# Attention output product split into two schedule steps, with reordered first projection pieces and earlier square sums on the tensor engine

A Trainium2 kernel in raw Bass, reviewed for correctness before it was run.

## The reference

~~~python
import math
import jax, jax.numpy as jnp
from jax import lax
import numpy as np
D_MODEL = 1024
BATCH = 1
SEQ = 512
DEPTH = 2
N_A_LAYERS = DEPTH // 2
N_B_LAYERS = DEPTH - N_A_LAYERS
CONV_WIDTH = 31
D_FF = 2816
FFN_CONV_WIDTH = 3
N_HEADS = 8
HEAD_DIM = 64
V_DIM = 2 * HEAD_DIM
Q_BLOCK = 128
EPS = 1e-6
NEG_INF = -1e30
kernel_name = "yoco_conformer_diffattn_convffn"
def lambda_init_fn(layer_idx):
    return 0.8 - 0.6 * math.exp(-0.3 * layer_idx)
def rms_norm(x, g):
    xf = x.astype(jnp.float32)
    y = xf * lax.rsqrt(jnp.mean(xf * xf, axis=-1, keepdims=True) + EPS)
    return (y * g.astype(jnp.float32)).astype(x.dtype)
def layer_norm(x, g, b):
    xf = x.astype(jnp.float32)
    mu = jnp.mean(xf, axis=-1, keepdims=True)
    xc = xf - mu
    y = xc * lax.rsqrt(jnp.mean(xc * xc, axis=-1, keepdims=True) + EPS)
    return (y * g.astype(jnp.float32) + b.astype(jnp.float32)).astype(x.dtype)
def causal_depthwise_conv(u, w, b):
    width, c = w.shape
    y = lax.conv_general_dilated(
        u, w.reshape(width, 1, c).astype(u.dtype), window_strides=(1,),
        padding=[(width - 1, 0)], dimension_numbers=('NWC', 'WIO', 'NWC'),
        feature_group_count=c)
    return y + b.astype(u.dtype)
def conformer_conv_module(x, norm_g, pw1_w, pw1_b, dw_w, dw_b, ln_g, ln_b, pw2_w, pw2_b):
    h = rms_norm(x, norm_g)
    u = h @ pw1_w + pw1_b
    u = u[..., :D_MODEL] * jax.nn.sigmoid(u[..., D_MODEL:])
    u = causal_depthwise_conv(u, dw_w, dw_b)
    u = jax.nn.silu(layer_norm(u, ln_g, ln_b))
    return x + u @ pw2_w + pw2_b
def conv_ffn(x, norm_g, w_in, dw_w, dw_b, w_out):
    h = rms_norm(x, norm_g)
    u = causal_depthwise_conv(h @ w_in, dw_w, dw_b)
    gate, up = u[..., :D_FF], u[..., D_FF:]
    return x + (jax.nn.silu(gate) * up) @ w_out
def diff_attention(q, k, v, lam):
    b, s = q.shape[0], q.shape[1]
    nb = s // Q_BLOCK
    scale = HEAD_DIM ** -0.5
    q_blocks = jnp.moveaxis(q.reshape(b, nb, Q_BLOCK, N_HEADS, 2, HEAD_DIM), 1, 0)
    key_pos = jnp.arange(s)
    vf = v.astype(jnp.float32)
    def one_block(args):
        qb, start = args
        scores = jnp.einsum('bqhcd,bkhcd->bhcqk', qb, k,
                            preferred_element_type=jnp.float32) * scale
        q_pos = start + jnp.arange(Q_BLOCK)
        causal = key_pos[None, :] <= q_pos[:, None]
        probs = jax.nn.softmax(jnp.where(causal, scores, NEG_INF), axis=-1)
        diff = probs[:, :, 0] - lam * probs[:, :, 1]
        return jnp.einsum('bhqk,bkhe->bqhe', diff, vf)
    out = lax.map(one_block, (q_blocks, jnp.arange(nb) * Q_BLOCK))
    return jnp.moveaxis(out, 0, 1).reshape(b, s, N_HEADS, V_DIM)
def setup_inputs(seed: int = 0) -> dict:
    key = jax.random.key(seed)
    ks = iter(jax.random.split(key, 40))
    def nrm(shape, scale):
        return jax.random.normal(next(ks), shape, jnp.float32) * scale
    def gain(shape):
        return 1.0 + 0.05 * jax.random.normal(next(ks), shape, jnp.float32)
    na, nbl, d = N_A_LAYERS, N_B_LAYERS, D_MODEL
    qk_width = N_HEADS * 2 * HEAD_DIM
    v_width = N_HEADS * V_DIM
    return {
        "x": nrm((BATCH, SEQ, d), 1.0),
        "conv_norm_g": gain((na, d)),
        "conv_pw1_w": nrm((na, d, 2 * d), d ** -0.5),
        "conv_pw1_b": nrm((na, 2 * d), 0.02),
        "conv_dw_w": nrm((na, CONV_WIDTH, d), CONV_WIDTH ** -0.5),
        "conv_dw_b": nrm((na, d), 0.02),
        "conv_ln_g": gain((na, d)),
        "conv_ln_b": nrm((na, d), 0.02),
        "conv_pw2_w": nrm((na, d, d), d ** -0.5),
        "conv_pw2_b": nrm((na, d), 0.02),
        "kv_norm_g": gain((d,)),
        "w_k": nrm((d, qk_width), d ** -0.5),
        "w_v": nrm((d, v_width), d ** -0.5),
        "k_norm_g": gain((HEAD_DIM,)),
        "attn_norm_g": gain((nbl, d)),
        "w_q": nrm((nbl, d, qk_width), d ** -0.5),
        "q_norm_g": gain((nbl, HEAD_DIM)),
        "lambda_q1": nrm((nbl, HEAD_DIM), 0.1),
        "lambda_k1": nrm((nbl, HEAD_DIM), 0.1),
        "lambda_q2": nrm((nbl, HEAD_DIM), 0.1),
        "lambda_k2": nrm((nbl, HEAD_DIM), 0.1),
        "subln_g": gain((nbl, V_DIM)),
        "w_o": nrm((nbl, v_width, d), v_width ** -0.5),
        "ffn_norm_g": gain((DEPTH, d)),
        "ffn_w_in": nrm((DEPTH, d, 2 * D_FF), d ** -0.5),
        "ffn_dw_w": nrm((DEPTH, FFN_CONV_WIDTH, 2 * D_FF), FFN_CONV_WIDTH ** -0.5),
        "ffn_dw_b": nrm((DEPTH, 2 * D_FF), 0.02),
        "ffn_w_out": nrm((DEPTH, D_FF, d), D_FF ** -0.5),
    }
def reference(x, conv_norm_g, conv_pw1_w, conv_pw1_b, conv_dw_w, conv_dw_b, conv_ln_g, conv_ln_b,
              conv_pw2_w, conv_pw2_b, kv_norm_g, w_k, w_v, k_norm_g, attn_norm_g, w_q, q_norm_g,
              lambda_q1, lambda_k1, lambda_q2, lambda_k2, subln_g, w_o, ffn_norm_g, ffn_w_in,
              ffn_dw_w, ffn_dw_b, ffn_w_out):
    b, s, _ = x.shape
    for layer in range(DEPTH):
        if layer < N_A_LAYERS:
            i = layer
            x = conformer_conv_module(x, conv_norm_g[i], conv_pw1_w[i], conv_pw1_b[i], conv_dw_w[i],
                                      conv_dw_b[i], conv_ln_g[i], conv_ln_b[i], conv_pw2_w[i],
                                      conv_pw2_b[i])
        else:
            j = layer - N_A_LAYERS
            if j == 0:
                hk = rms_norm(x, kv_norm_g)
                k_sh = rms_norm((hk @ w_k).reshape(b, s, N_HEADS, 2, HEAD_DIM), k_norm_g)
                v_sh = (hk @ w_v).reshape(b, s, N_HEADS, V_DIM)
            lam_init = lambda_init_fn(layer)
            lam = (jnp.exp(jnp.sum(lambda_q1[j].astype(jnp.float32) * lambda_k1[j].astype(jnp.float32)))
                   - jnp.exp(jnp.sum(lambda_q2[j].astype(jnp.float32) * lambda_k2[j].astype(jnp.float32)))
                   + lam_init)
            h = rms_norm(x, attn_norm_g[j])
            q = rms_norm((h @ w_q[j]).reshape(b, s, N_HEADS, 2, HEAD_DIM), q_norm_g[j])
            o = diff_attention(q, k_sh, v_sh, lam)
            o = rms_norm(o, subln_g[j]) * (1.0 - lam_init)
            x = x + (o.reshape(b, s, N_HEADS * V_DIM) @ w_o[j].astype(jnp.float32)).astype(x.dtype)
        x = conv_ffn(x, ffn_norm_g[layer], ffn_w_in[layer], ffn_dw_w[layer], ffn_dw_b[layer],
                     ffn_w_out[layer])
    return x
_drawn_inputs = setup_inputs
def setup_inputs(seed=0):
    import zlib
    import numpy as np
    out = dict(_drawn_inputs(seed))
    spreads = {}
    factors = {'conv_ln_b': 2.674,
     'k_norm_g': 3.409,
     'attn_norm_g': 3.393,
     'q_norm_g': 2.799,
     'lambda_k1': 4.885,
     'lambda_q2': 5.458,
     'lambda_k2': 8.0,
     'ffn_dw_b': 2.812}
    for name, (base, spread) in spreads.items():
        noise = np.random.default_rng([zlib.crc32(name.encode()), seed]).standard_normal(out[name].shape)
        drawn = base * np.exp(spread * noise) if base else spread * noise
        out[name] = __import__('jax').numpy.asarray(drawn.astype(out[name].dtype))
    for name, factor in factors.items():
        out[name] = (out[name] * factor).astype(out[name].dtype)
    return out
~~~

## The kernel before

This version passed the check below.

Parts that the change does not touch are left out, as marked.

~~~python
import math
from contextlib import ExitStack, contextmanager
import numpy as np
import concourse.bass as bass
from concourse import mybir
F32 = mybir.dt.float32
F32R = mybir.dt.float32r
BF16 = mybir.dt.bfloat16
ALU = mybir.AluOpType
ACT = mybir.ActivationFunctionType
AX_X = mybir.AxisListType.X
P = 128
D = 1024
SEQ = 512
KT = D // P
TB = SEQ // P
TAPS = 31
D_FF = 2816
FT = D_FF // P
FTAPS = 3
HEADS = 8
HD = 64
VD = 2 * HD
EPS = 1e-6
NEG = -1e30
LAM_INIT = 0.8 - 0.6 * math.exp(-0.3)
RING = 2
SLOT = KT * 2 * P
TILE0 = 2
GROUPS = HEADS // 2
CHUNKS = [KT, KT, FT - 2 * KT]
DVE_TILES = [0, 1, 2, 3]
PE_TILES = [4, 5, 6, 7]
PHASES = 2
FIRST_PARAMS = 3 * KT
WARM = 14
OFFSETS = (TAPS + 1) // PHASES
BAND = (TAPS + 2) * HD
HALF_SEQ = SEQ // PHASES
PHASE_COLS = HALF_SEQ + OFFSETS - 1
BANDS = PHASES * len(PE_TILES)
PARAM_WIDTHS = [
    ("conv_norm_g", KT), ("pw1_b", 2 * KT), ("dw_w", KT * TAPS), ("dw_b", KT), ("ln_g", KT), ("ln_b", KT),
    ("pw2_b", KT), ("kv_norm_g", KT), ("attn_norm_g", KT), ("ffn_norm_g", 2 * KT), ("ffn_dw_w", 2 * 2 * FT * FTAPS),
    ("ffn_dw_b", 2 * 2 * FT), ("k_norm_g", 1), ("q_norm_g", 1), ("subln_g", 1),
]
PARAM_AT = {}
N_PARAMS = 0
for _name, _width in PARAM_WIDTHS:
    PARAM_AT[_name] = N_PARAMS
    N_PARAMS += _width
def unit_plan():
    first, widths = {}, []
    def phase(name, count, width=SLOT):
        first[name] = len(widths)
        widths.extend([width] * count)
    def ffn(layer):
        for c, tiles in enumerate(CHUNKS):
            phase(("in", layer, c), tiles)
            phase(("out", layer, c), KT // 2, tiles * 2 * P)
    phase("pw1", KT)
    phase("pw2", KT // 2)
    ffn(0)
    phase("kqv", GROUPS * 3)
    phase("wo", KT // 2)
    ffn(1)
    starts = [sum(widths[:n]) for n in range(len(widths) + 1)]
    return first, widths, starts
FIRST, WIDTHS, STARTS = unit_plan()
UNITS = len(WIDTHS)
SETS = [[3], [2, 0], [1]]
ORDER = [b for blocks in SETS for b in blocks]
PLACE = {b: ORDER.index(b) for b in ORDER}
SET_OF = {b: n for n, blocks in enumerate(SETS) for b in blocks}
COLUMN = {3: 0, 2: 0, 0: 3 * P, 1: 0}
TRI = {b: b * (b + 1) // 2 * P for b in ORDER}
def component(h, n, c):
    return 8 * h + 2 * PLACE[SETS[n][0]] + (c + 1) * len(SETS[n])
SLOTS = [["turn K"], [], ["turn C"], ["turn Q"], ["output"], ["score A"], ["norm output"], ["score B"],
         [], ["turn A", "turn output"], ["score C"], ["turn B"]]
LATE = ("turn C", "output", "norm output", "turn output")
LEAD = 20
WO_PAIRS = [2, 3, 0, 1]
PART = 5
HELD = 6
FILL = {q: [("part",) + divmod(n, PART) for n in (2 * q, 2 * q + 1)] for q in range(10)}
for n in range(4 * HELD):
    FILL.setdefault(10 + 10 * n // (4 * HELD), []).append(("held",) + divmod(n, HELD))
FILL.update({LEAD + 1: [("held", 0, 6), ("held", 1, 6)], LEAD + 2: [("held", 2, 6), ("held", 3, 6)],
             LEAD + 3: [("last", m, k) for m in range(3) for k in (PART, PART + 1)]})
PART_ADDED = {3: 0, 5: 1, 8: 2, 10: 3}
LETTER = {"A": 0, "B": 1, "C": 2}
def attention_schedule(dense, step):
    for i in range(LEAD + 24 * GROUPS):
        dense(*(divmod(i, 24) if i < 24 * GROUPS else (GROUPS, i - 24 * GROUPS)))
        if i >= LEAD:
            h, slot = divmod(i - LEAD, 12)
            for name in SLOTS[slot]:
                if name not in LATE:
                    step(h, name)
                elif h:
                    step(h - 1, name)
    for n, name in enumerate(LATE):
        step(HEADS - 1, name)
        dense(GROUPS, LEAD + n)
class Own:
    def __init__(self, engine, semaphore):
        self.engine, self.semaphore, self.base, self.count = engine, semaphore, 0, 0
    def mark(self, instruction):
        instruction.then_inc(self.semaphore, 1)
        self.count += 1
        return self.count
    def wait(self, count):
        self.engine.wait_ge(self.semaphore, self.base + count)
    @contextmanager
    def loop(self, times, each):
        before = self.base + self.count
        with self.engine.Fori(0, times) as i:
            self.base, self.count = before + each * i, 0
            yield i
            assert self.count == each, (self.count, each)
        self.base, self.count = before + each * times, 0
def trunk(nc, x_t, stream, params, lambdas, out_t):
    with ExitStack() as ctx:
        def sb(name, shape, dtype=F32):
            return ctx.enter_context(nc.sbuf_tensor(name, shape, dtype))
        def sem(name):
            return ctx.enter_context(nc.semaphore(name))
        HOME = 2048
        top = -(-nc.sbuf_base // HOME) * HOME
        def put(name, at, shape, dtype=F32):
            size = 2 if dtype == BF16 else 4
            end = at + -(-math.prod(shape[1:]) * size // 64) * 64
            return nc.alloc_sbuf_tensor_at(name, shape, dtype, offset=at)[(slice(None),) * len(shape)], end
        x, at = put("x", top, [P, KT, SEQ])
        xg_hi, at = put("xg_hi", at, [P, KT, SEQ], F32R)
# ... lines 137 to 166 left out
        o_scale = small[:, 52:56]
        half = small[:, 56:57]
        dw_b_sum = small[:, 57:58]
        dw_b_mean = small[:, 58:59]
# ... lines 171 to 176 left out
        UP = SEQ + FTAPS - 1
        ffn_u, at = put("ffn_u", own_area, [P, 4, UP])
        ffn_t, at = put("ffn_t", at, [P, 4, SEQ])
        CP = SEQ + TAPS - 1
# ... lines 181 to 191 left out
        lam_prod, at = put("lam_prod", at, [P, 2, HD])
        v_both, at = put("v_both", area, [P, 2, 2, TB, 2 * VD], F32R)
        v_hi, v_lo = v_both[:, 0], v_both[:, 1]
        k_sb, at = put("k_sb", at, [P, 2, TB, 2 * P])
        q_sb, at = put("q_sb", at, [P, 2, TB, 2 * P])
        kq_sq, at = put("kq_sq", at, [P, TB, 2 * P])
        kT_hi, at = put("kT_hi", at, [P, SEQ], F32R)
        kT_lo, at = put("kT_lo", at, [P, SEQ], F32R)
        qT_hi, at = put("qT_hi", at, [P, SEQ], F32R)
        qT_lo, at = put("qT_lo", at, [P, SEQ], F32R)
        dT_hi, at = put("dT_hi", at, [P, 10 * P], F32R)
        dT_lo, at = put("dT_lo", at, [P, 10 * P], F32R)
        prob, at = put("prob", at, [P, 2, 2, SEQ])
        o_sb, at = put("o_sb", at, [P, TB, VD])
        bank = [ctx.enter_context(nc.psum_tensor(f"bank{n}", [P, SEQ], F32)) for n in range(8)]
        CONV = (4, 5, 6)
        BIAS = 3
        VAR = 0
        band = nc.dram_tensor("band", (len(PE_TILES), P, BAND), F32, kind="Internal").ap()
        NORM = 7
        WO_LAST = (4, 5, 6, 2)
        OUT = (7, 7, 6, 6)
# ... lines 214 to 277 left out
        turned_hi = sem("turned_hi")
        turned_lo = sem("turned_lo")
        s_done = sem("s_done")
        m_done = sem("m_done")
# ... lines 282 to 284 left out
        dT_h = sem("dT_h")
        dT_l = sem("dT_l")
        o_done = sem("o_done")
        o_added = sem("o_added")
        o_squared = sem("o_squared")
# ... lines 290 to 304 left out
        XG = {"conv": 0, "ffn0": KT, "kqv": 2 * KT, "ffn1": 3 * KT}
        SQ = XG
# ... lines 307 to 314 left out
        def _(sp):
# ... lines 316 to 332 left out
            def scatter(pair):
                sp.wait_ge(band_zero[pair], 32)
                for i in (2 * pair, 2 * pair + 1):
                    for h in range(2):
                        sp.dma_start(bass.AP(band.tensor, (i * P + h * HD) * BAND + HD, [[BAND + 1, HD], [HD, TAPS]]),
                                     bass.AP(params.tensor, h * HD * N_PARAMS + PARAM_AT["dw_w"] + PE_TILES[i] * TAPS,
                                             [[N_PARAMS, HD], [1, TAPS]]),
                                     allow_slow_non_contiguous=True).then_inc(band_set, 16)
            sp.wait_ge(zeros_set, 1)
            for n in range(RING, KT, RING):
# ... lines 343 to 388 left out
        def _(pool):
# ... lines 390 to 398 left out
            pool.affine_select(out=mask16[:, :], in_=mask16[:, :], compare_op=ALU.is_ge, fill=NEG, base=0,
                               pattern=[[-1, P]], channel_multiplier=1).then_inc(const_ready, 1)
            pool.memset(half[:, :], -0.5).then_inc(const_ready, 1)
            pool.wait_ge(const_ready, 4)
            pool.memset(zeros, 0.0).then_inc(zeros_set, 1)
# ... lines 404 to 416 left out
            def dense(g, q):
# ... lines 418 to 420 left out
                if q in (5, 8):
                    u = q // 8
                    pool.wait_ge(kq_summed, 2 * g + u + 1)
                    own.wait(own.mark(pool.tensor_scalar(kq_scale, stat, 1.0 / HD, EPS, ALU.mult, ALU.add)))
                    own.wait(own.mark(power(kq_scale, kq_scale, [P, 4 * TB])))
                    by_block = kq_scale.rearrange("p (b c) -> p b c", c=4)
                    pool.tensor_tensor(by_block, by_block, rs_t.rearrange("p (b c) -> p b c", c=1).broadcast_to([P, TB, 4]),
                                       ALU.mult).then_inc(kq_rooted, 1)
            def step(h, name):
                if name == "output":
                    pool.wait_ge(o_squared, h + 1)
                    own.wait(own.mark(pool.tensor_scalar(o_in, o_ms, 1.0 / VD, EPS, ALU.mult, ALU.add)))
                    own.wait(own.mark(power(o_in, o_in, [P, TB])))
                    pool.tensor_tensor(o_scale, o_in, inv[:, h % 2, :, 0], ALU.mult).then_inc(o_root, 1)
            attention_schedule(dense, step)
        @block.scalar
        def _(act):
# ... lines 438 to 445 left out
            def split_gained(n, parts):
# ... lines 447 to 450 left out
                for k in (2 * part + i for part in parts for i in range(2)):
                    cols = slice(k * 2 * P, (k + 1) * 2 * P)
                    got = act.activation(w_hi[:, j, cols], w_raw[:, j, cols], ACT.Copy, scale=p(row_gain[n], k))
                    if k % 2:
                        got.then_inc(w_hi_part, 1)
            def xg_tile(stage, k, square=True):
                scale = p(gains[stage][0], gains[stage][1] + k) if gains[stage] else 1.0
                act.activation(xg_hi[:, k, :], x[:, k, :], ACT.Copy, scale=scale).then_inc(xg_hi_done, 1)
# ... lines 459 to 550 left out
            def projection_end():
                for k in range(KT):
                    act.wait_ge(x_new, SQ["ffn1"] - KT + k + 1)
                    if k == 0:
                        act.wait_ge(tiles, TILE0 + 2 * FIRST["wo"] + 2)
# ... lines 556 to 559 left out
            def ffn(layer, next_stage):
                for c, count in enumerate(CHUNKS):
# ... lines 562 to 564 left out
                    if c == 0:
                        if layer == 0:
                            split_weights(n0 + 1, 1)
                        mean_square(1 if layer == 0 else 3)
                    def unit(i, j):
                        n, f, t = n0 + j + 2 * i, f0 + j + 2 * i, t0 + j + 2 * i
                        for s in range(2):
# ... lines 572 to 590 left out
            def dense(g, q):
# ... lines 592 to 622 left out
                if g == 0 and q == 1:
                    act.wait_ge(norm_mm, 3)
                    act.activation(rs_t_in, bank[NORM][:, 0:TB], ACT.Sqrt, bias=eps, scale=1.0 / D).then_inc(norm_ms, 1)
                if u < 2 and part % 2 == 1:
                    act.wait_ge(tiles, TILE0 + 2 * n + part // 2 + 1)
# ... lines 628 to 679 left out
        def _(dve):
# ... lines 681 to 706 left out
            dve.sem_inc(dve_const, 1)
            def first_weights(signal, cols):
                dve.wait_ge(signal, 1)
                return dve.tensor_tensor(w_lo[:, 0, cols], w_raw[:, 0, cols], w_hi[:, 0, cols].bitcast(F32), sub)
            first_weights(w_first_hi, slice(0, SLOT // 2)).then_inc(w_first_lo, 1)
            dve.wait_ge(par_in, 16)
            def add_square(stage, k):
# ... lines 714 to 720 left out
            for k in range(KT):
                dve.wait_ge(x_in[k], 16)
                xg_lo_tile("conv", k)
                if k == 1:
                    first_weights(w_hi_done, slice(SLOT // 2, SLOT)).then_inc(w_lo_done, 1)
                if 4 <= k < KT - 1:
                    add_square("conv", k - 3)
# ... lines 728 to 853 left out
            def projection_end():
                dve.wait_ge(part_added, 4)
                for k in range(KT):
# ... lines 857 to 861 left out
                    if k % 2:
                        dve.wait_ge(x_new, SQ["ffn1"] - KT + k + 1)
                        dve.sem_inc(banks_free, 1)
                    if k == 3:
# ... lines 866 to 868 left out
            def ffn(layer, next_stage):
# ... lines 870 to 873 left out
                for c, count in enumerate(CHUNKS):
                    n0 = FIRST["in", layer, c]
                    f0 = layer * FT + sum(CHUNKS[:c])
                    t0 = sum(CHUNKS[:c])
                    def unit(i, j, split=True):
                        n, f, t = n0 + j + 2 * i, f0 + j + 2 * i, t0 + j + 2 * i
                        for s in range(2):
# ... lines 881 to 912 left out
            def dense(g, q):
# ... lines 914 to 955 left out
                if part % 2 == 1:
                    if g == 0 and q == 1:
                        dve.wait_ge(norm_ms, 3)
                        dve.reciprocal(rs_t, rs_t_in).then_inc(norm_rs, 1)
                        dve.wait_ge(norm_rs, 3)
                    if u == 2:
                        dve.wait_ge(v_hi_s, 2 * g + part // 2 + 1)
                        for b in (part - 1, part):
                            of = bank[2 * (n % RING) + part // 2][:, (b % 2) * 2 * P:(b % 2 + 1) * 2 * P]
                            got = dve.scalar_tensor_tensor(out=v_lo[:, g % 2, b, :], in0=of, scalar=rs_t[:, b:b + 1],
                                                           in1=v_hi[:, g % 2, b, :].bitcast(F32), op0=ALU.mult, op1=sub)
                        got.then_inc(v_half, 1)
                        if part == 3:
# ... lines 969 to 977 left out
            def d_lo(h, n):
                dve.wait_ge(dT_h, 3 * h + n + 1)
                for b in SETS[n]:
                    w = (b + 1) * P
                    got = dve.tensor_tensor(dT_lo[:, TRI[b]:TRI[b] + w], bank[6][:, COLUMN[b]:COLUMN[b] + w],
                                            dT_hi[:, TRI[b]:TRI[b] + w].bitcast(F32), sub)
                got.then_inc(dT_l, 1)
            def maxima(h, n):
                for c in range(2):
                    dve.wait_ge(s_done, component(h, n, c))
                    for b in SETS[n]:
                        dve.tensor_reduce(neg_max[:, 2 * b + c:2 * b + c + 1],
                                          bank[4 + c][:, COLUMN[b]:COLUMN[b] + (b + 1) * P],
                                          AX_X, ALU.max, negate=True).then_inc(m_done, 1)
            def differ(h, n):
                if (h, n) == (0, 0):
# ... lines 994 to 996 left out
                dve.wait_ge(e_done, component(h, n, 1))
                lo, hi = min(SETS[n]), max(SETS[n]) + 1
                rows = slice(lo, hi, hi - 1 - lo if hi - lo > 1 else 1)
                total = prob_sum.rearrange("p (b c) -> p b c", c=2)
                own.wait(own.mark(dve.reciprocal(inv[:, h % 2, rows, :], total[:, rows, :])))
                own.wait(own.mark(dve.scalar_tensor_tensor(out=ratio[:, rows], in0=inv[:, h % 2, rows, 1], scalar=neg_lam,
                                                           in1=total[:, rows, 0], op0=ALU.mult, op1=ALU.mult)))
                for b in SETS[n]:
                    w = slice(COLUMN[b], COLUMN[b] + (b + 1) * P)
                    dve.scalar_tensor_tensor(out=prob[:, n % 2, 0, w], in0=prob[:, n % 2, 1, w],
                                             scalar=ratio[:, b:b + 1], in1=prob[:, n % 2, 0, w],
                                             op0=ALU.mult, op1=ALU.add).then_inc(d_done, 1)
            def step(h, name):
                if name == "turn K":
                    dve.wait_ge(turned_hi, 2 * h + 1)
                    dve.scalar_tensor_tensor(out=kT_lo[:, :], in0=bank[7][:, :], scalar=p("k_norm_g"),
                                             in1=kT_hi[:, :].bitcast(F32), op0=ALU.mult, op1=sub).then_inc(turned_lo, 1)
                elif name == "turn Q":
                    dve.wait_ge(turned_hi, 2 * h + 2)
                    dve.scalar_tensor_tensor(out=qT_lo[:, :], in0=bank[6][:, :], scalar=gq8,
                                             in1=qT_hi[:, :].bitcast(F32), op0=ALU.mult, op1=sub).then_inc(turned_lo, 1)
                elif name == "output":
                    for half in range(2):
                        dve.wait_ge(o_done, 2 * h + half + 1)
                        both = bank[OUT[2 * half]][:, :].rearrange("p (b s d) -> p b d s", s=2, d=VD)
                        dve.tensor_reduce(o_sb[:, 2 * half:2 * half + 2, :], both, AX_X, ALU.add).then_inc(o_added, 1)
                elif name == "norm output":
                    dve.wait_ge(o_root, h + 1)
                    dve.wait_ge(o_added, 2 * h + 2)
                    dve.tensor_tensor(o_sb[:, :, :], o_sb[:, :, :],
                                      o_scale.rearrange("p (b d) -> p b d", d=1).broadcast_to([P, TB, VD]),
                                      ALU.mult).then_inc(o_normed, 1)
                elif name == "turn output":
                    dve.wait_ge(oT_h, h + 1)
                    dve.scalar_tensor_tensor(out=act_lo[:, h, :], in0=bank[7][:, :], scalar=gsub,
                                             in1=act_hi[:, h, :].bitcast(F32), op0=ALU.mult, op1=sub).then_inc(oT_l, 1)
                elif name == "score A":
                    maxima(h, 0)
                elif name == "score B":
                    differ(h, 0)
                    maxima(h, 1)
                elif name == "turn A":
                    differ(h, 1)
                    d_lo(h, 0)
                elif name == "score C":
                    maxima(h, 2)
                elif name == "turn B":
                    differ(h, 2)
                    d_lo(h, 1)
                elif name == "turn C":
                    d_lo(h, 2)
            attention_schedule(dense, step)
# ... lines 1049 to 1051 left out
        def _(pe):
            def weights(w, j, k, m):
                return w[:, j, (k * 2 + m) * P:(k * 2 + m + 1) * P]
            def passes(out, j, m, k, hi, lo, first, last, whi=w_hi, wlo=w_lo):
                for s, (w, v) in enumerate(((whi, hi), (whi, lo), (wlo, hi))):
                    got = pe.matmul(out, weights(w, j, k, m), v[:, k, :], start=(k == first and s == 0),
                                    stop=(k == last and s == 2), skip_group_check=True)
                return got
            def begin(n):
                pe.wait_ge(w_lo_done, n + 1)
                pe.wait_ge(banks_free, n + 1)
            def unit(n, j, hi, lo, count, late=0, ready=None, between=None, at=None, begun=False, each=None):
                if begun:
                    pe.wait_ge(w_first_lo, 1)
# ... lines 1066 to 1073 left out
                for m, k in order:
                    if ready and m == 0:
                        ready(k)
                    got = passes(bank[2 * j + m][:, :], j, m, k, hi, lo, 0, count - 1)
                    if k == count - 1:
                        got.then_inc(tiles, 1)
                    if between and (m, k) == (0, at):
                        between()
                    if each and m == 0:
                        each(k)
            def square_sum(stage_n):
                pe.wait_ge(sq_added, 2 + KT * (stage_n + 1))
                pe.matmul(bank[NORM][:, :], ones[:, :], sq_sum, start=True, stop=True).then_inc(norm_mm, 1)
            def square_add(k):
                pe.wait_ge(sq_done, SQ["ffn1"] + k + 1)
                pe.matmul(bank[NORM][:, :], ones[:, :], sq[:, k % 2, :], start=(k == 0), stop=(k == KT - 1),
                          skip_group_check=True).then_inc(norm_mm if k == KT - 1 else sq_added, 1)
            def xg_ready(stage):
                return lambda k: pe.wait_ge(xg_lo_done, XG[stage] + k + 1)
            pe.wait_ge(dve_const, 1)
            pe.wait_ge(const_ready, 4)
            pe.sem_inc(tiles, TILE0)
            for _ in range(WARM):
                pe.matmul(bank[0][:, 0:P], ident[:, :], ones[:, :], start=True, stop=True)
            def first_ready(k):
                if k == KT // 2:
                    begin(0)
                xg_ready("conv")(k)
            unit(0, 0, xg_hi, xg_lo, KT, 4, first_ready, begun=True)
            unit(1, 1, xg_hi, xg_lo, KT, between=lambda: square_sum(0), at=1)
            with pe.Fori(1, KT // 2) as i:
                for j in range(2):
                    unit(2 * i + j, j, xg_hi, xg_lo, KT)
            def mean(m, start=False, stop=False):
                return pe.matmul(bank[NORM][:, :], ones[:, :], conv_c[:, m, :], start=start, stop=stop, skip_group_check=True)
            for n in range(BANDS):
                tile, h = divmod(n, 2)
                pe.wait_ge(u_split, tile + 1)
                pe.wait_ge(band_in[band_slot(n)], band_count(n))
                if n >= len(CONV):
                    pe.wait_ge(band_out, n - len(CONV) + 1)
                for o in range(OFFSETS):
                    got = pe.matmul(bank[CONV[n % len(CONV)]][:, 0:HALF_SEQ], band_home(n)[:, o * P:(o + 1) * P],
                                    u2[:, n, o:o + HALF_SEQ], start=o == 0, stop=o == OFFSETS - 1, skip_group_check=True)
                got.then_inc(band_used, 1)
                if n == 1:
                    pe.wait_ge(bias_summed, 1)
                    pe.wait_ge(banks_free, RING + KT)
                    pe.matmul(bank[BIAS][:, 0:1], ones[:, :], dw_b_sum, start=True, stop=True,
                              skip_group_check=True).then_inc(bias_mm, 1)
                if h == 1:
                    if tile < len(DVE_TILES) - 1:
                        pe.wait_ge(c_done, tile + 1)
                        mean(DVE_TILES[tile], start=tile == 0)
                    if tile:
                        pe.wait_ge(band_out, 2 * tile)
                        mean(PE_TILES[tile - 1])
            pe.wait_ge(c_done, len(DVE_TILES))
            mean(DVE_TILES[-1])
            pe.wait_ge(band_out, BANDS)
            mean(PE_TILES[-1], stop=True).then_inc(mean_mm, 1)
            for k in range(KT):
                pe.wait_ge(xc_sq, k + 1)
                pe.matmul(bank[VAR][:, :], ones[:, :], ln_sq[:, k % 2, :], start=k == 0, stop=k == KT - 1).then_inc(var_mm, 1)
            def residual_units(first, hi, lo, count, late, ready):
                unit(first, 0, hi, lo, count, late, ready)
                unit(first + 1, 1, hi, lo, count)
                unit(first + 2, 0, hi, lo, count)
                unit(first + 3, 1, hi, lo, count)
            residual_units(FIRST["pw2"], act_hi, act_lo, KT, KT, lambda k: pe.wait_ge(a_lo_done, 2 + k + 1))
            def ffn(layer):
                hi, lo = xg_hi, xg_lo
                for c, count in enumerate(CHUNKS):
                    n0 = FIRST["in", layer, c]
                    i0 = 0
                    if c == 0:
                        if layer == 0:
                            unit(n0, 0, hi, lo, KT, 2, xg_ready("ffn0"), lambda: square_sum(1), KT - 3)
                        else:
                            unit(n0, 0, hi, lo, KT, 2, xg_ready("ffn1"), each=lambda k: k > 3 and square_add(k))
                        unit(n0 + 1, 1, hi, lo, KT)
                        i0 = 1
                    with pe.Fori(i0, count // 2) as i:
                        for j in range(2):
                            unit(n0 + 2 * i + j, j, hi, lo, KT)
                    a0 = 2 + KT + layer * FT + sum(CHUNKS[:c])
                    residual_units(FIRST["out", layer, c], act_hi, act_lo, count, 2, lambda k: pe.wait_ge(a_lo_done, a0 + k + 1))
            ffn(0)
            def dense(g, q):
                if g == GROUPS:
                    for kind, tile, k in FILL.get(q, []):
                        pe.wait_ge(oT_l, k + 1)
                        if kind == "part":
                            if k == 0 and tile % 2 == 0:
                                begin(FIRST["wo"] + tile // 2)
                            got = passes(bank[tile][:, :], tile // 2, tile % 2, k, act_hi, act_lo, 0, PART - 1)
                            if k == PART - 1:
                                got.then_inc(part_done, 1)
                        elif kind == "held":
                            if k == 0:
                                pe.wait_ge(part_added, tile + 1)
                                pe.wait_ge(w_lo_done, FIRST["wo"] + RING + tile // 2 + 1)
                            passes(bank[tile][:, :], tile // 2, tile % 2, k, act_hi, act_lo, 0, KT - 1, wo_hi, wo_lo)
                        else:
                            if (tile, k) == (0, PART):
                                pe.wait_ge(e_done, 8 * HEADS)
                            passes(bank[WO_LAST[tile]][:, :], tile // 2, tile % 2, k, act_hi, act_lo, PART, KT - 1)
                    return
                u, b = divmod(q // 2, 4)
                n = FIRST["kqv"] + 3 * g + u
                j = n % RING
                if q % 8 == 0:
                    begin(n)
                out = bank[2 * j + b // 2][:, (b % 2) * 2 * P:(b % 2 + 1) * 2 * P]
                for k in range(q % 2 * 4, q % 2 * 4 + 4):
                    if g == 0 and q < 2:
                        xg_ready("kqv")(k)
                    for s, (v, w) in enumerate(((xg_hi, w_hi), (xg_hi, w_lo), (xg_lo, w_hi))):
                        got = pe.matmul(out, v[:, k, b * P:(b + 1) * P], w[:, j, k * 2 * P:(k + 1) * 2 * P],
                                        start=(k == 0 and s == 0), stop=(k == KT - 1 and s == 2),
                                        skip_group_check=True)
                if q % 4 == 3:
                    got.then_inc(tiles, 1)
                if g == 0 and q == 1:
                    pe.wait_ge(sq_added, 2 + 3 * KT)
                    for t in range(TB):
                        last = pe.matmul(bank[NORM][:, t:t + 1], sq_sum[:, t * P:(t + 1) * P], ones[:, 0:1],
                                         start=True, stop=True, skip_group_check=True)
                    last.then_inc(norm_mm, 1)
            def turn(h, n):
                pe.wait_ge(d_done, 4 * h + PLACE[SETS[n][-1]] + 1)
                for b in SETS[n]:
                    for k in range(b + 1):
                        at = COLUMN[b] + k * P
                        got = pe.transpose(bank[6][:, at:at + P], prob[:, n % 2, 0, at:at + P], ident[:, :])
                got.then_inc(dt_done, 1)
            def scores(h, n):
                if 8 * h + 2 * PLACE[SETS[n][0]]:
                    pe.wait_ge(e_done, 8 * h + 2 * PLACE[SETS[n][0]])
                def block(c, b):
                    return bank[4 + c][:, COLUMN[b]:COLUMN[b] + (b + 1) * P]
                for b in SETS[n]:
                    qs = slice(b * P, (b + 1) * P)
                    for s, (q, k) in enumerate(((qT_hi, kT_hi), (qT_hi, kT_lo), (qT_lo, kT_hi))):
                        for c in range(2):
                            rows = slice(c * HD, (c + 1) * HD)
                            pe.matmul(block(c, b), q[rows, qs], k[rows, 0:(b + 1) * P],
                                      start=(s == 0 and b == SETS[n][0]), stop=False, skip_group_check=True)
                for c in range(2):
                    for b in SETS[n]:
                        pe.matmul(block(c, b)[:, b * P:(b + 1) * P], ident16[:, :], mask16[:, :], start=False, stop=True,
                                  skip_group_check=True).then_inc(s_done, 1)
            def step(h, name):
                g, r = divmod(h, 2)
                cols = slice(r * P, (r + 1) * P)
                if name == "turn K":
                    pe.wait_ge(kq_normed, 2 * g + 1)
                    if h >= 2:
                        pe.wait_ge(oT_l, h - 1)
                    for b in range(TB):
                        got = pe.transpose(bank[7][:, b * P:(b + 1) * P], k_sb[:, g % 2, b, cols], ident[:, :])
                    got.then_inc(turned, 1)
                elif name == "turn Q":
                    pe.wait_ge(kq_normed, 2 * g + 2)
                    if h:
                        pe.wait_ge(dT_l, 3 * h)
                    for b in range(TB):
                        got = pe.transpose(bank[6][:, b * P:(b + 1) * P], q_sb[:, g % 2, b, cols], ident[:, :])
                    got.then_inc(turned, 1)
                elif name == "output":
                    pe.wait_ge(dT_l, 3 * h + 3)
                    for b in range(TB):
                        if b % 2 == 0:
                            pe.wait_ge(turned_lo, min(2 * h + 3 + b // 2, 2 * HEADS))
                        of = bank[OUT[b]][:, b % 2 * 2 * VD:(b % 2 + 1) * 2 * VD].rearrange("p (s d) -> p s d", s=2)
                        for k in range(b + 1):
                            at = TRI[b] + k * P
                            pe.matmul(of, dT_hi[:, at:at + P], v_both[:, :, g % 2, k, cols], start=(k == 0), stop=(k == b),
                                      skip_group_check=True)
                            got = pe.matmul(of[:, 0, :], dT_lo[:, at:at + P], v_hi[:, g % 2, k, cols], start=False,
                                            stop=(k == b), skip_group_check=True)
                        if b % 2:
                            got.then_inc(o_done, 1)
                elif name == "turn output":
                    pe.wait_ge(o_normed, h + 1)
                    for b in range(TB):
                        got = pe.transpose(bank[7][:, b * P:(b + 1) * P], o_sb[:, b, :], ident[:, :])
                    got.then_inc(oT_done, 1)
                elif name == "score A":
                    pe.wait_ge(turned_lo, 2 * h + 2)
                    scores(h, 0)
                elif name.startswith("score"):
                    scores(h, LETTER[name[-1]])
                elif name == "turn A":
                    if h:
                        pe.wait_ge(o_squared, h)
                    turn(h, 0)
                elif name == "turn B":
                    pe.wait_ge(dT_l, 3 * h + 1)
                    turn(h, 1)
                elif name == "turn C":
                    pe.wait_ge(dT_l, 3 * h + 2)
                    turn(h, 2)
            attention_schedule(dense, step)
            pe.wait_ge(oT_l, HEADS)
            for tile in range(4):
                passes(bank[tile][:, :], tile // 2, tile % 2, KT - 1, act_hi, act_lo, 0, KT - 1, wo_hi, wo_lo).then_inc(tiles, 1)
            for m in range(3):
                if m == 2:
                    square_add(0)
                    square_add(1)
                passes(bank[WO_LAST[m]][:, :], m // 2, m % 2, KT - 1, act_hi, act_lo, PART, KT - 1).then_inc(tiles, 1)
            pe.wait_ge(x_new, SQ["ffn1"] - KT + 3)
            for k in range(PART, KT):
                got = passes(bank[WO_LAST[3]][:, :], 1, 1, k, act_hi, act_lo, PART, KT - 1)
            got.then_inc(tiles, 1)
            square_add(2)
            square_add(3)
            ffn(1)
def column_tiles(v):
    return v.reshape(-1, P).T
def unit_block(w, rows, columns):
    w = w[rows[0] * P:(rows[0] + rows[1]) * P]
    w = np.concatenate([w[:, c * P:(c + 1) * P] for c in columns], axis=1)
    return w.reshape(rows[1], P, 2 * P).transpose(1, 0, 2).reshape(P, rows[1] * 2 * P)
def stream_of(i):
    blocks = []
    pairs = [(2 * u, 2 * u + 1) for u in range(KT // 2)]
# ... lines 1302 to 1314 left out
def kernel(**inputs):
    import concourse.bacc as _bacc
    from concourse.bass_utils import run_bass_kernel_spmd as _run
    i = {name: np.asarray(v) for name, v in inputs.items()}
    twice = lambda v: np.concatenate([v, v]).reshape(P, 1)
    params = np.concatenate([
        column_tiles(i["conv_norm_g"]), column_tiles(i["conv_pw1_b"]),
# ... lines 1322 to 1334 left out
    }
    nc = _bacc.Bacc("TRN2", target_bir_lowering=False, num_devices=1)
    args = [nc.dram_tensor(n, a.shape, F32, kind="ExternalInput").ap() for n, a in arrays.items()]
    out = nc.dram_tensor("out_t", (D, SEQ), F32, kind="ExternalOutput").ap()
# ... lines 1339 to 1342 left out
~~~

## The change

The change gives the tensor engine finer interleaving. The attention output product becomes two halves, "output" and "output end", placed one slot apart with a piece of dense work between them. The first four K projection pieces run in the order 0, 2, 1, 3, so that the pieces needing only the first four `xg` tiles go first and the later tiles have more time to arrive. In the second feed-forward block, the square sums 4 to 7 are spread earlier through the first unit by `SQUARE_AT`, so the norm statistic is ready sooner.

~~~diff
--- before.py
+++ after.py
@@ -75,11 +75,11 @@
 COLUMN = {3: 0, 2: 0, 0: 3 * P, 1: 0}
 TRI = {b: b * (b + 1) // 2 * P for b in ORDER}
 def component(h, n, c):
     return 8 * h + 2 * PLACE[SETS[n][0]] + (c + 1) * len(SETS[n])
-SLOTS = [["turn K"], [], ["turn C"], ["turn Q"], ["output"], ["score A"], ["norm output"], ["score B"],
+SLOTS = [["turn K"], [], ["turn C"], ["turn Q"], ["output"], ["output end", "score A"], ["norm output"], ["score B"],
          [], ["turn A", "turn output"], ["score C"], ["turn B"]]
-LATE = ("turn C", "output", "norm output", "turn output")
+LATE = ("turn C", "output", "output end", "norm output", "turn output")
 LEAD = 20
 WO_PAIRS = [2, 3, 0, 1]
 PART = 5
 HELD = 6
@@ -87,8 +87,10 @@
 for n in range(4 * HELD):
     FILL.setdefault(10 + 10 * n // (4 * HELD), []).append(("held",) + divmod(n, HELD))
 FILL.update({LEAD + 1: [("held", 0, 6), ("held", 1, 6)], LEAD + 2: [("held", 2, 6), ("held", 3, 6)],
              LEAD + 3: [("last", m, k) for m in range(3) for k in (PART, PART + 1)]})
+SQUARE_AT = {0: 4, 2: 5, 4: 6, 5: 7}
+FIRST_PIECES = [0, 2, 1, 3]
 PART_ADDED = {3: 0, 5: 1, 8: 2, 10: 3}
 LETTER = {"A": 0, "B": 1, "C": 2}
 def attention_schedule(dense, step):
     for i in range(LEAD + 24 * GROUPS):
@@ -1149,9 +1151,9 @@
                     if c == 0:
                         if layer == 0:
                             unit(n0, 0, hi, lo, KT, 2, xg_ready("ffn0"), lambda: square_sum(1), KT - 3)
                         else:
-                            unit(n0, 0, hi, lo, KT, 2, xg_ready("ffn1"), each=lambda k: k > 3 and square_add(k))
+                            unit(n0, 0, hi, lo, KT, 2, xg_ready("ffn1"), each=lambda k: k in SQUARE_AT and square_add(SQUARE_AT[k]))
                         unit(n0 + 1, 1, hi, lo, KT)
                         i0 = 1
                     with pe.Fori(i0, count // 2) as i:
                         for j in range(2):
@@ -1178,24 +1180,25 @@
                             if (tile, k) == (0, PART):
                                 pe.wait_ge(e_done, 8 * HEADS)
                             passes(bank[WO_LAST[tile]][:, :], tile // 2, tile % 2, k, act_hi, act_lo, PART, KT - 1)
                     return
-                u, b = divmod(q // 2, 4)
+                at = FIRST_PIECES[q] if g == 0 and q < 4 else q
+                u, b = divmod(at // 2, 4)
                 n = FIRST["kqv"] + 3 * g + u
                 j = n % RING
                 if q % 8 == 0:
                     begin(n)
                 out = bank[2 * j + b // 2][:, (b % 2) * 2 * P:(b % 2 + 1) * 2 * P]
-                for k in range(q % 2 * 4, q % 2 * 4 + 4):
-                    if g == 0 and q < 2:
+                for k in range(at % 2 * 4, at % 2 * 4 + 4):
+                    if g == 0 and at < 2:
                         xg_ready("kqv")(k)
                     for s, (v, w) in enumerate(((xg_hi, w_hi), (xg_hi, w_lo), (xg_lo, w_hi))):
                         got = pe.matmul(out, v[:, k, b * P:(b + 1) * P], w[:, j, k * 2 * P:(k + 1) * 2 * P],
-                                        start=(k == 0 and s == 0), stop=(k == KT - 1 and s == 2),
+                                        start=(k == 0 and s == 0 and (g, at) != (0, 2)), stop=(k == KT - 1 and s == 2),
                                         skip_group_check=True)
                 if q % 4 == 3:
                     got.then_inc(tiles, 1)
-                if g == 0 and q == 1:
+                if g == 0 and q == 2:
                     pe.wait_ge(sq_added, 2 + 3 * KT)
                     for t in range(TB):
                         last = pe.matmul(bank[NORM][:, t:t + 1], sq_sum[:, t * P:(t + 1) * P], ones[:, 0:1],
                                          start=True, stop=True, skip_group_check=True)
@@ -1222,8 +1225,22 @@
                 for c in range(2):
                     for b in SETS[n]:
                         pe.matmul(block(c, b)[:, b * P:(b + 1) * P], ident16[:, :], mask16[:, :], start=False, stop=True,
                                   skip_group_check=True).then_inc(s_done, 1)
+            def product(h, half):
+                g, r = divmod(h, 2)
+                cols = slice(r * P, (r + 1) * P)
+                pe.wait_ge(dT_l, 3 * h + 3)
+                pe.wait_ge(turned_lo, min(2 * h + 3 + half, 2 * HEADS))
+                for b in (2 * half, 2 * half + 1):
+                    of = bank[OUT[b]][:, b % 2 * 2 * VD:(b % 2 + 1) * 2 * VD].rearrange("p (s d) -> p s d", s=2)
+                    for k in range(b + 1):
+                        at = TRI[b] + k * P
+                        pe.matmul(of, dT_hi[:, at:at + P], v_both[:, :, g % 2, k, cols], start=(k == 0), stop=(k == b),
+                                  skip_group_check=True)
+                        got = pe.matmul(of[:, 0, :], dT_lo[:, at:at + P], v_hi[:, g % 2, k, cols], start=False,
+                                        stop=(k == b), skip_group_check=True)
+                got.then_inc(o_done, 1)
             def step(h, name):
                 g, r = divmod(h, 2)
                 cols = slice(r * P, (r + 1) * P)
                 if name == "turn K":
@@ -1240,21 +1257,11 @@
                     for b in range(TB):
                         got = pe.transpose(bank[6][:, b * P:(b + 1) * P], q_sb[:, g % 2, b, cols], ident[:, :])
                     got.then_inc(turned, 1)
                 elif name == "output":
-                    pe.wait_ge(dT_l, 3 * h + 3)
-                    for b in range(TB):
-                        if b % 2 == 0:
-                            pe.wait_ge(turned_lo, min(2 * h + 3 + b // 2, 2 * HEADS))
-                        of = bank[OUT[b]][:, b % 2 * 2 * VD:(b % 2 + 1) * 2 * VD].rearrange("p (s d) -> p s d", s=2)
-                        for k in range(b + 1):
-                            at = TRI[b] + k * P
-                            pe.matmul(of, dT_hi[:, at:at + P], v_both[:, :, g % 2, k, cols], start=(k == 0), stop=(k == b),
-                                      skip_group_check=True)
-                            got = pe.matmul(of[:, 0, :], dT_lo[:, at:at + P], v_hi[:, g % 2, k, cols], start=False,
-                                            stop=(k == b), skip_group_check=True)
-                        if b % 2:
-                            got.then_inc(o_done, 1)
+                    product(h, 0)
+                elif name == "output end":
+                    product(h, 1)
                 elif name == "turn output":
                     pe.wait_ge(o_normed, h + 1)
                     for b in range(TB):
                         got = pe.transpose(bank[7][:, b * P:(b + 1) * P], o_sb[:, b, :], ident[:, :])
~~~

## The check

The check is the build for the chip, then a run in the instruction-level simulator with its race detector on. The run must end, and the outputs must be finite and agree with the reference within bounds. The ways it can end:

A. it passes
B. a data race: two accesses to the same memory (SBUF, PSUM or DRAM) that nothing orders, a PSUM bank conflict among them
C. a semaphore race: a wait that different increments can meet, or an increment or clear that is not ordered with a wait and can change what the wait sees
D. deadlock or hang: instructions wait on each other for ever, whether the build finds the cycle, the simulator stops, or the run times out
E. NaN or inf turns up in an output or on the way
F. wrong values: finite, but they differ from the reference by more than the check allows
G. a read of memory that was never written or still holds another tile's data, or an access out of bounds
H. the build refuses the kernel: no space, an operand or instruction that the hardware rules do not allow, or a check of the builder such as low-precision accumulation
I. the chip stops the program with an error

## The review, before the run

**Tail of the schedule, bank 6 (least trusted).** `LATE` grows from four names to five, but the tail still runs `step(HEADS - 1, name)` and then `dense(GROUPS, LEAD + n)`. The `FILL` keys `LEAD + 1` to `LEAD + 3` are unchanged.
- Old tail: turn C, 20; output, 21; norm output, 22; turn output, 23.
- New tail: turn C, 20; output, 21; output end, 22; norm output, 23; turn output, 24.

The `("last", m, k)` work at 23 therefore now comes before "turn output". For m = 2 it writes `bank[WO_LAST[2]]`, which is bank 6, with `start` at k = PART. `OUT = (7, 7, 6, 6)` makes bank 6 also the destination of `product(7, 1)`. DVE reads it in "output", half 1: `dve.tensor_reduce(o_sb[...], both, ...)` after `o_done` reaches 16.

In the old order, PE passed `pe.wait_ge(o_normed, h + 1)` in "turn output" before the "last" work. DVE raises `o_normed` after both reduces, so that wait covered the read.

In the new order, PE waits on these between `product(7, 1)` and the bank 6 matmul:
- `oT_l >= 7` for the held pieces. That is head 6's turn, which DVE issues before output 7.
- `oT_l >= 6` and `oT_l >= 7` for the last pieces.
- `e_done >= 64`, which is head 7's exponentials, before the product.

"norm output" has no PE branch. No wait depends on DVE having finished the half-1 reduce. About 18 matmuls separate the two in time (6 held, 6 on bank 4, 6 on bank 5), so values would probably survive, but nothing orders the write after the read. The Trainium skill's page "PSUM — Partial Sum Buffer" asks for semaphore guarding by bank and quadrant; this is the same bank and all quadrants.

**Banks 4 and 5 in the tail.** `e_done >= 64` covers their readers. Safe.

**Deadlock through the split.** DVE's "output" at slot 4 now waits for `o_done` 2h+2, which PE raises one dense piece later. For steps in the main loop that piece is q = 1 or 13, so `begin` (q % 8 == 0) is not reached. With g = GROUPS, FILL[1] and FILL[13] need `oT_l` of at most 4, long since met. In the tail, FILL[21] needs 7, also met. No cycle.

**Bank 6 and 7 reuse in the main loop.** `product(h-1, 1)` waits `turned_lo` 2h+2, DVE's read of turn Q. "turn A" waits `o_squared`, which follows the reduce. Bank 7 gets the 2h+1 wait, and "turn output" waits `o_normed`. Safe.

**`dT`, `v_both`, `o_done`.** Two increments per head, as before. The next head's `dT` copies follow `dt_done`, which is later in PE order than `product(h-1, 1)`. Safe.

**First pieces.** Piece 2 (b = 1) shares a bank with piece 0 and now has no `start`. Piece 0's `start` clears the written bits of the whole bank, so piece 2 overwrites and then accumulates, and it does not clear the written bits of b = 0's partial sum. `scores` already relies on this for blocks 2 and 0. `xg_ready` covers k 0–3 at q = 0 and 4–7 at q = 2, and q = 1 and 3 inherit those waits. `tiles` is still raised at q = 3, after all four pieces.

**Norm matmuls at q = 2.** ACT waits `norm_mm` at q = 3 and DVE waits `norm_ms` there. PE up to q = 2 needs the `xg` tiles, which the old q = 1 also needed before its norm matmul. No cycle.

**`SQUARE_AT`.** Squares 4 and 5 need slots freed by adds 2 and 3, issued before `ffn(1)`. Squares 6 and 7 need adds 4 and 5, issued after k = 0 and k = 2. Order and counts are unchanged. The ACT lines producing the squares are not shown; their order is presumed to be by tile.

**Shapes, numerics, build.** `product` is the old loop body with the same slices. `at` is local in each function.

Chances: A 9, B 83, C 1, D 4, E 0.5, F 1.5, G 0.5, H 0.5, I 0.

Forecast: B

## The result

The version failed with a data race.

~~~text
PsumBankConflict: PSUM bank conflict (core 0): DVE READ(bank6) and the earlier PE WRITE(bank6) both use PSUM bank 6, partitions 0-31, and nothing orders them: the earlier instruction is PE instruction #4222 and engine DVE is only synchronized with PE instructions through #4203. Two engines may not access one 2048-byte PSUM bank within the same 32-partition quadrant at the same time, reads included and whether or not their bytes overlap (here partitions 0-127 on PE and 0-127 on DVE): the bank is one single-ported RAM per partition and the hardware does not arbitrate. On trn2 the NEFF runs to completion and NRT reports TRAINIUM_NC_ERROR_TYPE_PSUM_COLLISION (NRT_EXEC_COMPLETED_WITH_ERR, code 1004), a colliding read can return corrupted data and a colliding Activation or DVE write is mostly dropped; measured for every pairing of a PE write, an Activation read or write and a DVE read or write in one block, clean across quadrants and across banks. Order the two with a semaphore wait, or put them on different banks. (neuron-cc's scheduler fences such pairs, in a pass concourse does not run; Tile serializes the accesses to each PSUM bank.)
Prior Instruction I-8727 :  PE Matmult wait:S[oT_l]>=6 out=[dt.float32@bank6_set:[[512, 128], [1, 512]]] in=[dt.float32r@act_hi_61_set+2560:[[4096, 128], [1, 512]], dt.float32r@w_hi_53_set+3328:[[4096, 128], [1, 128]]] start_tensor_calc=True stop_tensor_calc=False tile_size=(128, 128) tile_position=(0, 0) 
Current Instruction I-4173 : DVE TensorReduce wait:S[o_done]>=16 out=[dt.float32@o_sb_89_set+256:[[512, 128], [1, 256]]] in=[dt.float32@bank6_set:[[512, 128], [256, 2], [1, 128], [128, 2]]] op=AluOpType.add axis=AxisListType.X  update:S[o_added]++1
~~~

## The repair

A later version passed the same check. Against the failing version:

~~~diff
--- before.py
+++ after.py
@@ -80,20 +80,20 @@
          [], ["turn A", "turn output"], ["score C"], ["turn B"]]
 LATE = ("turn C", "output", "output end", "norm output", "turn output")
 LEAD = 20
 WO_PAIRS = [2, 3, 0, 1]
 PART = 5
 HELD = 6
 FILL = {q: [("part",) + divmod(n, PART) for n in (2 * q, 2 * q + 1)] for q in range(10)}
 for n in range(4 * HELD):
     FILL.setdefault(10 + 10 * n // (4 * HELD), []).append(("held",) + divmod(n, HELD))
-FILL.update({LEAD + 1: [("held", 0, 6), ("held", 1, 6)], LEAD + 2: [("held", 2, 6), ("held", 3, 6)],
-             LEAD + 3: [("last", m, k) for m in range(3) for k in (PART, PART + 1)]})
+FILL.update({LEAD + 2: [("held", 0, 6), ("held", 1, 6)], LEAD + 3: [("held", 2, 6), ("held", 3, 6)],
+             LEAD + 4: [("last", m, k) for m in range(3) for k in (PART, PART + 1)]})
 SQUARE_AT = {0: 4, 2: 5, 4: 6, 5: 7}
 FIRST_PIECES = [0, 2, 1, 3]
 PART_ADDED = {3: 0, 5: 1, 8: 2, 10: 3}
 LETTER = {"A": 0, "B": 1, "C": 2}
 def attention_schedule(dense, step):
     for i in range(LEAD + 24 * GROUPS):
         dense(*(divmod(i, 24) if i < 24 * GROUPS else (GROUPS, i - 24 * GROUPS)))
         if i >= LEAD:
             h, slot = divmod(i - LEAD, 12)
~~~

## Why

**The fault.** The tail of `attention_schedule` pairs each late step with a piece of dense work by its position in `LATE`:

`for n, name in enumerate(LATE):` / `step(HEADS - 1, name)` / `dense(GROUPS, LEAD + n)`

The change inserts "output end" as the third of five names. "norm output" moves from 22 to 23 and "turn output" from 23 to 24. The keys of `FILL` were left as they were, so the `("last", m, k)` work stays at `LEAD + 3`, which is 23. It now runs before "turn output" instead of after it.

That step held the ordering. Its tensor-engine branch begins with `pe.wait_ge(o_normed, h + 1)`. The vector engine raises `o_normed` in "norm output", after `dve.wait_ge(o_added, 2 * h + 2)`, so that wait covers both reduces of the output banks. "norm output" has no tensor-engine branch and orders nothing on that engine.

**The two accesses in the message.**
- The read waits for `o_done>=16` and writes `o_sb` at +256. With `2 * h + half + 1`, that is h = 7, half = 1. It reads `bank[OUT[2]]`, bank 6.
- The write waits for `oT_l>=6`, so k = 5. It reads `act_hi` at 5 × 512 = 2560 and weights at 2048 + 10 × 128 = 3328, which is j = 1, m = 0, so tile 2. `WO_LAST[2]` is 6, and `start_tensor_calc=True` marks the first pass. It is the first "last" matmul on bank 6.

**The count.** The vector engine is synchronized through #4203 and the write is #4222, 19 later. After the last matmul of `product(7, 1)` the tensor engine issues 3 + 3 "held" matmuls at 22, then 6 on bank 4 and 6 on bank 5 at 23. The 19th is the first on bank 6. This fits #4203 being the matmul that raises `o_done` to 16, if the waits do not count as separate instructions.

None of the waits in between (`oT_l` up to 7, `e_done` of 64) depends on that reduce.

**The repair.** The line that cures the race moves the "last" work to `LEAD + 4`. Dense piece 24 follows `step(HEADS - 1, "turn output")`, so the tensor engine has passed `o_normed >= 8` before it touches bank 6. This restores the order the passing version had. It is a real ordering through a semaphore and does not merely hide the access from the checker.

Moving the four "held" pieces from 21 and 22 to 22 and 23 is not needed for this race. They write banks 0 to 3. The move keeps their old places next to "norm output" and the step before it. A repair that moved only the "last" entry is not run.

The rest of the change stays in the passing version: `product`, `FIRST_PIECES`, the dropped `start` for piece (0, 2), the later norm matmuls and `SQUARE_AT`. None of these caused the failure.

**Not settled.** The message calls the PE write the earlier access. No output values are shown, so it is not known whether the reduce in the simulator took overwritten data. The report also stops at the first conflict, but the later version's pass shows no fault left after the `FILL` move that the check can see.

## On a chip

It could do real harm on a chip. By the Trainium skill's page "PSUM — Partial Sum Buffer", a matmul write and a vector read of one bank and quadrant at the same time raise `PSUM_COLLISION` (status 1004) and can give the reader wrong data. If the write simply lands first, the code shows that the reduce would sum partial `w_o` products in place of head 7's output for query blocks 2 and 3; how often either happens was not run.

## The review in hindsight

The review was right. The deciding step was laying out the old and new tail with numbers and seeing that the work at 23 "now comes before "turn output"". It then listed each wait the tensor engine passes between `product(7, 1)` and the bank 6 matmul and found none that depends on the half-1 reduce. The tool named the same pair, and the review's 18 intervening matmuls fit the distance from #4203 to #4222.

One inference was weak: "so values would probably survive". It assumed that 18 matmuls give the vector engine enough time, without estimating the work in front of that read, such as the half-0 reduce. The message lists the write as the earlier access, so the run gives the assumption no support. It did not affect the letter, since the missing order is enough for the race detector.

## What to carry to other kernels

When a step is inserted into a list whose index also selects other work, recompute every table keyed by that index and check which steps each entry now precedes. When work moves ahead of a step, look for waits inside that step that later work relied on without naming them. For each PSUM bank written again, name the semaphore wait that covers the previous reader; a run of other matmuls in between is not an order.
